# A change to a kernel

A Trainium2 kernel in raw Bass. Each change is traced through the code before it is run; then its result is given, and at the end why.

## The inputs

From the reference program:

~~~python
D_MODEL = 1024
BATCH = 1
SEQ = 256
DEPTH = 1
DEC_BATCH = 8
DEC_SEQ = 4
PAST_LEN = 2048
PAGE_SIZE = 128
D_MIX = D_MODEL
D_CONV = D_MIX // 2
D_POOL = D_MIX - D_CONV
CONV_HEADS = 8
CONV_W = 3
POOL_WINDOWS = (2, 4, 8, 16)
N_POOL_GROUPS = len(POOL_WINDOWS)
POOL_GROUP = D_POOL // N_POOL_GROUPS
POOL_BUF = max(POOL_WINDOWS) - 1
D_IN = 3 * D_CONV + D_POOL
N_EXPERTS = 32
TOP_K = 4
D_FF = D_MODEL
SWIGLU_LIMIT = 7.0
SWIGLU_ALPHA = 1.702
EPS = 1e-5
kernel_name = "hymba_conv_pool_moe_step"
_drawn_inputs = setup_inputs
def setup_inputs(seed: int = 0) -> dict:
    key = jax.random.key(seed)
    ks = jax.random.split(key, 20)
    f = jnp.float32
    n = lambda k, s, sc: jax.random.normal(k, s, f) * sc
    return {
        "x_prompt": n(ks[0], (BATCH, SEQ, D_MODEL), 1.0),
        "x_sample": n(ks[1], (DEC_BATCH, DEC_SEQ, D_MODEL), 1.0),
        "state_conv": n(ks[2], (DEPTH, DEC_BATCH, CONV_W - 1, D_CONV), 1.0),
        "state_pool": n(ks[3], (DEPTH, DEC_BATCH, POOL_BUF, D_POOL), 1.0),
        "norm_mix_g": 1.0 + n(ks[4], (DEPTH, D_MODEL), 0.01),
        "w_in": n(ks[5], (DEPTH, D_MODEL, D_IN), D_MODEL ** -0.5),
        "conv_w": n(ks[6], (DEPTH, CONV_W, D_CONV), CONV_W ** -0.5),
        "pool_w": n(ks[7], (DEPTH, N_POOL_GROUPS, POOL_GROUP, POOL_GROUP), POOL_GROUP ** -0.5),
        "pool_scale": 1.0 + n(ks[8], (DEPTH, D_POOL), 0.1),
        "w_out": n(ks[9], (DEPTH, D_MIX, D_MODEL), D_MIX ** -0.5),
        "norm_ffn_g": 1.0 + n(ks[10], (DEPTH, D_MODEL), 0.01),
        "router_w": n(ks[11], (DEPTH, D_MODEL, N_EXPERTS), D_MODEL ** -0.5),
        "router_b": n(ks[12], (DEPTH, N_EXPERTS), 0.01),
        "exp_w1": n(ks[13], (DEPTH, N_EXPERTS, D_MODEL, 2 * D_FF), D_MODEL ** -0.5),
        "exp_b1": n(ks[14], (DEPTH, N_EXPERTS, 2 * D_FF), 0.01),
        "exp_w2": n(ks[15], (DEPTH, N_EXPERTS, D_FF, D_MODEL), D_FF ** -0.5),
        "exp_b2": n(ks[16], (DEPTH, N_EXPERTS, D_MODEL), 0.01),
        "final_norm_g": 1.0 + n(ks[17], (D_MODEL,), 0.01),
    }
def setup_inputs(seed=0):
    import zlib
    import numpy as np
    out = dict(_drawn_inputs(seed))
    spreads = {}
    factors = {'router_b': 2.938, 'exp_b1': 8.0, 'exp_b2': 8.0, 'final_norm_g': 5.725}
    for name, (base, spread) in spreads.items():
        noise = np.random.default_rng([zlib.crc32(name.encode()), seed]).standard_normal(out[name].shape)
        drawn = base * np.exp(spread * noise) if base else spread * noise
        out[name] = __import__('jax').numpy.asarray(drawn.astype(out[name].dtype))
    for name, factor in factors.items():
        out[name] = (out[name] * factor).astype(out[name].dtype)
    return out
~~~

## The kernel

This version passes the check below. Parts that the changes do not touch are left out, as marked.

~~~python
from contextlib import ExitStack
import concourse.bass as bass
from concourse import mybir
F32 = mybir.dt.float32
F32R = mybir.dt.float32r
I32 = mybir.dt.int32
U32 = mybir.dt.uint32
ALU = mybir.AluOpType
ACT = mybir.ActivationFunctionType
AX = mybir.AxisListType
P = 128
BANK = 512
# ... lines 13 to 18 left out
SLOTS = 64
UNITS = 4
# ... lines 21 to 23 left out
        self.sem, self.base, self.n = sem, 0, 0
    def inc(self, instruction, by=1):
# ... lines 26 to 29 left out
def hybrid_moe_layer(nc, x_prompt, x_sample, state_conv, state_pool, norm_mix_g, w_in, conv_w,
# ... lines 31 to 33 left out
    _, NP, D = x_prompt.shape
    NB, NT, _ = x_sample.shape
    NS = NB * NT
    T = NP + NS
    DC, DPL = state_conv.shape[3], state_pool.shape[3]
    CB, PB = state_conv.shape[2], state_pool.shape[2]
    E = router_w.shape[2]
    F = exp_w2.shape[2]
    KD = D // P
    KC = DC // P
    NTILE = (T + P - 1) // P
    rows = [min(P, T - P * t) for t in range(NTILE)]
    NG = len(WINDOWS)
    PAIRS = E // 2
    HALF = PAIRS // 2
    ROUNDS = (T + SLOTS - 1) // SLOTS
    W1N = 2 * F // BANK
    YN = D // BANK
# ... lines 52 to 55 left out
    CY = CL - CB
    ctx = ExitStack()
    with ctx:
        def sb(name, shape, dt=F32):
            return ctx.enter_context(nc.sbuf_tensor(name, shape, dt))
        def sem(name):
            return ctx.enter_context(nc.semaphore(name))
# ... lines 63 to 66 left out
        x_acc = sb("x_acc", [P, NTILE, D])
        x_norm = sb("x_norm", [P, NTILE, D])
# ... lines 69 to 73 left out
        gain = sb("gain", [P, D])
        back = sb("back", [P, 2, T], F32R)
# ... lines 76 to 85 left out
        ident = sb("ident", [P, P])
        before = sb("before", [P, P], F32R)
# ... lines 88 to 97 left out
        rms = sb("rms", [P, 3, NTILE])
# ... lines 99 to 110 left out
        psum = ctx.enter_context(nc.psum_tensor("psum", [P, 8, BANK], F32))
# ... lines 112 to 115 left out
        ring_w2 = ring[:].rearrange("p u e (j n) -> p u e j n", j=4)
# ... lines 117 to 169 left out
        x_high_samples = nc.alloc_sbuf_tensor_at("x_high_samples", [P, D], F32R, offset=work_at + 4 * D)
        x_low = nc.alloc_sbuf_tensor_at("x_low", [P, NTILE, D], F32R, offset=x_norm_at)
# ... lines 172 to 177 stand in the diff
        z_conv_parts = nc.alloc_sbuf_tensor_at("z_conv_parts", [P, KC, 2 * T], F32R, offset=work_at + 4 * KC * T)
        HIGH, LOW = slice(0, T), slice(T, 2 * T)
        OUT_BLOCKS = [(k, n) for ks in (range(KC, KD), range(KC)) for n in range(YN) for k in ks]
# ... lines 181 to 190 left out
        assert last_s + NG * NS <= 6 * D + 1024
        squared = (w2_flat[:, conv_at:conv_at + D], gain[:], w2_flat[:, conv_at:conv_at + D])
        LOW_ON_DVE = (0,)
        IN_COLUMNS = (3, 1, 2, 0)
# ... lines 195 to 206 stand in the diff
        REST_ORDER = (2, 0, 1)
        FIRST_SQUARES, LAST_SQUARES = NTILE, 3 * NTILE
# ... lines 209 to 220 left out
        states_landed = sem("states_landed")
        consts_landed = sem("consts_landed")
# ... lines 223 to 228 stand in the diff
        dve_step = sem("dve_step")
        pool_step = sem("pool_step")
        consts_made = sem("consts_made")
# ... lines 232 to 236 left out
        squares = sem("squares")
# ... lines 238 to 283 left out
        counts_ready = sem("counts_ready")
        g_final_landed = sem("g_final_landed")
# ... lines 286 to 289 left out
        used = sem("used")
# ... lines 291 to 293 left out
        y_ready = sem("y_ready")
# ... lines 295 to 311 left out
        h_t_read = sem("h_t_read")
        y_high_ready = sem("y_high_ready")
        y_low_ready = sem("y_low_ready")
        spread = sem("spread")
        spread_read = sem("spread_read")
        gained = sem("gained")
        sample_gained = sem("sample_gained")
        last_added = sem("last_added")
        final_act = sem("final_act")
        final_dve = sem("final_dve")
# ... lines 322 to 338 left out
        def arrivals(h, at_unit):
            return 64 * h + {-1: -16, 0: 16, 1: 32, 2: 64}[at_unit // UNITS]
        def reg(engine, value, top):
            return value if isinstance(value, int) else engine.snap(value, min_val=0, max_val=top)
        def more_rounds(engine):
            return engine.value_load(more_i[0:1, 0:1], min_val=0, max_val=ROUNDS - 1)
        def rounds_after_first(engine, more, run):
            with engine.If(more > 0):
                with engine.Fori(1, ROUNDS) as r:
                    with engine.If(more >= r):
                        run(r)
                    engine.nop()
                engine.nop()
            engine.nop()
        @block.sync
        def _(sp):
# ... lines 355 to 385 left out
            def load_w1(pair, i, slot, first=0, end=4, signal=None):
                kk, e = divmod(i, 2)
                rows = exp_w1[0][bass.ds(pair * 2 + e, 1), kk * 4 * P:(kk + 1) * 4 * P, :]
                nc.sync.dma_start(ring_w1[:, slot, first:end],
                                  rows.rearrange("e (p j) n -> p (e j) n", j=4)[:, first:end]
                                  ).then_inc(signal or landed[slot], 16)
            def load_w2(pair, kk, e, slot):
# ... lines 393 to 398 stand in the diff
                    nc.sync.dma_start(ring_w2[:, slot, e, first:end],
                                      rows.rearrange("e (p j) n -> p (e j) n", j=4)[:, first:end]).then_inc(signal, 16)
            def load_held():
                rows = exp_w1[0][PAIRS * 2 - 4, 0:4 * P, :]
                nc.sync.dma_start(held[:], rows.rearrange("(p j) n -> p j n", j=4)[:, 0:2]).then_inc(held_landed, 16)
            def load_first(h, pair):
                for i in range(4):
                    sp.wait_ge(used, 12 * h + i - 3)
                    load_w1(pair, i, i)
            def load_period(h, b, pair, last=False, kept=False):
# ... lines 409 to 419 stand in the diff
                        for e in range(2):
                            load_w2(pair - 1, i, e, slot)
            def load_second():
                sp.wait_ge(row_used, 1)
                load_w1(1, 0, 0, 0, 1, begun_landed[0])
                for i in range(2):
                    sp.wait_ge(half_used, i + 1)
                    load_w1(1, i, i, 0 if i else 1, 2, begun_landed[i])
                for i in range(2):
                    sp.wait_ge(used, i + 1)
                    load_w1(1, i, i, 2, 4)
                for i in range(2, 4):
                    sp.wait_ge(half_used, i + 1)
                    load_w1(1, i, i, 0, 2, begun_landed[i])
                    sp.wait_ge(used, i + 1)
                    load_w1(1, i, i, 2, 4)
                for i in range(2):
                    sp.wait_ge(half_used, 5 + i)
                    load_w2(0, i, 0, i)
                    sp.wait_ge(used, 5 + i)
                    load_w2(0, i, 1, i)
            def load_last(h):
# ... lines 442 to 453 stand in the diff
                    load_last(h0)
                    load_first(h0, 0)
                    load_held()
                if isinstance(r, int):
# ... lines 458 to 464 left out
                h7 = reg(nc.sync, r * HALF + HALF - 1, ROUNDS * HALF)
# ... lines 466 to 469 left out
            for i in range(2):
                for j in range(2):
                    sp.wait_ge(w_mix_used, KD * (2 * i + j + 1))
                    load_step(i, j)
            load_held()
            sp.wait_ge(z_conv_made, 1)
            nc.sync.dma_start(gain[:], final_norm_g[None, :].to_broadcast([P, D])).then_inc(g_final_landed, 16)
            sp.wait_ge(w_mix_used, IN_BLOCKS + KD)
            load_step(2, 1)
            sp.wait_ge(last_ready, 2)
            load_step(3, 0)
            sp.wait_ge(w_mix_used, IN_BLOCKS + 2 * KD)
            load_step(2, 0)
            sp.wait_ge(x1_turned, 2 * NTILE)
            load_step(3, 1)
            pairs(0)
            sp.wait_ge(counts_ready, 1)
# ... lines 487 to 502 stand in the diff
            sp.wait_ge(cache_stored, 16 * (3 + NB))
        @block.tensor
        def _(pe):
            mm = nc.tensor.matmul
            def keep_awake(times, moving, bank=6):
                for _ in range(times):
                    mm(psum[:, bank, 0:moving.shape[-1]], ident[:], moving, start=True, stop=True)
# ... lines 510 to 515 left out
            for t in range(NTILE):
                if t == 2:
                    pe.wait_ge(vec_begun, 16)
                    nc.tensor.transpose(psum[:, 7, 0:KD], vec_rows[0:KD], ident[0:KD, 0:KD]).then_inc(front_t, 1)
# ... lines 520 to 592 left out
            def route(m):
                g = m % 2
                pe.wait_ge(x1_ready, m + 1)
                mm(psum[g * E:(g + 1) * E, 7, 0:T], router_g[:, m, :], x1_t[:, m, :], start=(m < 2), stop=(m >= KD - 2),
                   skip_group_check=True)
# ... lines 598 to 602 left out
            for i, (k, n) in enumerate(OUT_BLOCKS):
# ... lines 604 to 609 left out
                first, final = k == KC, k == KC - 1
# ... lines 611 to 655 left out
            def add_b1(h, b, banks=range(W1N)):
                pe.wait_ge(picked_b1, 2 * h + b + 1)
                for bank in banks:
                    g, e = divmod(bank, 2)
                    mm(psum[:, bank, :], pick_b1[:, e], bias_parts[:, g, :], start=True, stop=False,
                       skip_group_check=True)
            def add_b2(h, b, y_bank=4):
                pe.wait_ge(picked_b2, 2 * h + b)
                for c in range(YN):
                    own = slice(2 * E * c, 2 * E * (c + 1))
                    mm(psum[:, y_bank + c, :], pick_b2[own], bias_parts[own, 2, :], start=True, stop=False,
                       skip_group_check=True)
            def gather_half(c):
                own = slice(c * BANK, (c + 1) * BANK)
# ... lines 670 to 724 left out
            def turn_caches():
# ... lines 726 to 728 left out
                for i in range(KC):
                    own = slice(i * P, (i + 1) * P)
                    turn(psum[0:CB, CACHE_BANK, own], u_first[:, i, :])
                    turn(psum[32:32 + NB * CB, CACHE_BANK, own], u_last[:, i, :])
# ... lines 733 to 739 stand in the diff
                direct = first and isinstance(h, int)
                if j == 0:
                    if direct or (isinstance(h, int) and h + b == 1):
# ... lines 743 to 749 stand in the diff
                    if late and b == 0 and i == 1 and j == 0 and g == 1:
                        add_b1(h, b, (3,))
                    if late and b == 1 and i == 0 and j < 2 and g == 1 - j:
                        pe.wait_ge(h_ready, 1 + j)
                        add_b1(h, b, (2 + j,))
                    for c in range(2):
                        weights = held if kept and j < 2 else ring_w1[:, slot]
                        last = mm(psum[c * SLOTS:(c + 1) * SLOTS, bank, :], gathered_t[:, 4 * kk + j, e, :],
                                  weights[:, j, (2 * g + c) * BANK:(2 * g + c + 1) * BANK],
                                  start=False, stop=(kk == 1 and j == 3), skip_group_check=True)
                if j == 3:
                    last.then_inc(used, 1)
                elif direct and i + j == 0:
# ... lines 763 to 793 stand in the diff
                    pe.wait_ge(h_t_read, 4 * h + 2 * b - 1 + j)
                    if j == 0:
                        pe.wait_ge(y_low_ready, 4 * h + 2 * b - 2)
                        pe.wait_ge(back_read, 2 * h + b - 1)
                else:
                    pe.wait_ge(spread_read, 12 * h + 6 * b - 13 + j)
                z = back[:, b, t * P:t * P + rows[t]]
                mm(psum[0:rows[t], 6 + j % 2, :], z, y_high[:, c, :], start=True, stop=False)
                mm(psum[0:rows[t], 6 + j % 2, :], z, y_low[:, c, :], start=False, stop=True).then_inc(spread, 1)
            def period(h, b, first=False, spreads=True, final=False, kept=False):
                direct = first and isinstance(h, int)
                second = isinstance(h, int) and h + b == 1
# ... lines 806 to 814 left out
                for i, j in steps:
# ... lines 816 to 818 left out
                    if (i, j) == (2, 0):
                        if direct:
                            gather_right()
                        if spreads:
                            pe.wait_ge(spread_read, 12 * h + 6 * b - 6)
                        elif not first:
                            pe.wait_ge(h_t_read, 4 * h + 2 * b)
                        turn_back(h, b)
                        if direct:
                            turn_right()
                    if direct and i % 2 == 0:
# ... lines 830 to 836 stand in the diff
                    if second and (i, j) == (0, 3):
                        pe.wait_ge(gt_read, KD)
                        turn_hidden(h, b)
                    if second and (i, j) == (2, 3):
# ... lines 841 to 848 left out
                elif not final:
                    pe.wait_ge(y_low_ready, 4 * h + 2 * b - 2)
                    if second:
                        pe.wait_ge(cache_read, 1)
                    add_b2(h, b)
# ... lines 854 to 887 stand in the diff
                    pe.wait_ge(bias_step, 6)
                    pe.wait_ge(x_half_copied, NTILE)
                    add_b1(0, 0, range(3))
                    keep_awake(1, ident[:], bank=7)
                    pe.wait_ge(x_norm_ready, NTILE)
                    pe.wait_ge(place_ready, 1)
                    gather_first(0)
                    pe.wait_ge(most_read, 1)
                    gather_first(1)
                else:
                    finish(reg(nc.tensor, r * HALF - 1, ROUNDS * HALF), h0)
                    pe.wait_ge(spread_read, 12 * h0)
                    gather(h0, 0)
                    turn_gathered(h0, 0)
                period(h0, 0, first=True, spreads=False)
                period(h0, 1, spreads=False)
                with nc.tensor.Fori(1, HALF - 1) as m:
# ... lines 905 to 919 stand in the diff
            nc.scalar.dma_start(x_acc[:, 1, :], x_prompt[0][P:2 * P, :]).then_inc(x_landed[1], 16)
            nc.scalar.dma_start(vec_rows[G_MIX:G_MIX + KD, :],
                                norm_mix_g[0].rearrange("(k c) -> k c", c=P)).then_inc(vec_begun, 16)
            nc.scalar.dma_start(x_acc[0:NS, 2, :], x_sample.rearrange("b t d -> (b t) d")).then_inc(x_landed[2], 16)
# ... lines 924 to 977 left out
            for i in range(3 + NB):
# ... lines 979 to 981 left out
                if i < 9:
# ... lines 983 to 985 left out
                    else:
                        if q == 1:
                            act.wait_ge(bias_high_ready, part + 1)
                        own = slice(2 * E * (q - 1), 2 * E * (q - 1) + E)
# ... lines 990 to 1023 left out
            for i, t in enumerate(REST_ORDER):
                act.wait_ge(x1_turned, NTILE + 1 + i)
                A(permuted(high_of(t)[:, BANK:D]), natural(psum[0:rows[t], TURNED_BANKS[1][t], :]), ACT.Copy,
                  scale=rms[0:rows[t], 1, t:t + 1]).then_inc(x_norm_ready, 1)
            for t in REST_ORDER:
                act.wait_ge(x_norm_ready, t + 1)
                A(high_of(t)[:, 0:BANK], x_norm[0:rows[t], t, 0:BANK], ACT.Copy).then_inc(x_high_made, 1)
            act.wait_ge(x_high_made, 1)
            A(x_low[NS:2 * NS, 2, :], high_of(2).bitcast(F32), ACT.Copy).then_inc(x_high_made, 1)
            def copy_gathered(h, b):
                for i, c in enumerate(gather_order(h, b)):
                    act.wait_ge(g_ready, 4 * h + 2 * b + i - 1)
                    A(gathered_rows[:, c * BANK:(c + 1) * BANK], psum[:, 6 + c, :], ACT.Copy).then_inc(g_read, 1)
            def copy_gathered_t(h, b):
                for c in range(2):
# ... lines 1039 to 1048 stand in the diff
                for at_row, n in ((0, CB), (32, NB * CB), (64, PB), (96, NS)):
                    last = A(cache_rows[at_row:at_row + n], psum[at_row:at_row + n, CACHE_BANK, :], ACT.Copy)
                last.then_inc(cache_read, 1)
# ... lines 1052 to 1059 left out
            def sigmoids(h, b):
                for c in range(2):
                    act.wait_ge(gate_ready, 4 * h + 2 * b + c + 1)
                    A(sig[:, c, :], gate_act[:, c, :], ACT.Sigmoid, scale=SWIGLU_ALPHA).then_inc(sig_ready, 1)
            def high_y(h, b, at_used, y_bank=4):
                for c in range(YN):
                    if c < YN - 1:
                        act.wait_ge(y_ready, 2 * h + b)
                    else:
                        act.wait_ge(used, at_used)
                    A(y_high[:, c, :], psum[:, y_bank + c, :], ACT.Copy, scale=gate_of[:, 1 - b:2 - b]).then_inc(y_high_ready, 1)
            def period(h, b, first=False, final=False):
                if not first:
                    copy_hidden_t(h, b)
# ... lines 1074 to 1079 stand in the diff
                if not first:
                    act.wait_ge(back_read, 2 * h + b)
                    if isinstance(h, int) and h + b == 1:
# ... lines 1083 to 1089 stand in the diff
                h0 = reg(nc.scalar, r * HALF, ROUNDS * HALF)
                if isinstance(r, int):
                    copy_first(2)
                    copy_first(3)
                    act.wait_ge(right_ready, 1)
                    A(gathered_rows[:, BANK:D], psum[:, 7, :], ACT.Copy).then_inc(right_read, 1)
                    act.wait_ge(right_t_ready, 1)
                    for k in range(4):
                        gain_gathered(4 + k, psum[:, 7, k * P:(k + 1) * P]).then_inc(first_read, 1)
                else:
                    finish(h0)
                    copy_gathered(h0, 0)
                    copy_gathered_t(h0, 0)
                period(h0, 0, first=True)
                period(h0, 1)
                with nc.scalar.Fori(1, HALF - 1) as m:
                    h = reg(nc.scalar, r * HALF + m, ROUNDS * HALF)
                    period(h, 0)
                    period(h, 1)
                h7 = reg(nc.scalar, r * HALF + HALF - 1, ROUNDS * HALF)
                period(h7, 0)
                period(h7, 1, final=True)
            round_of(0)
            act.wait_ge(counts_ready, 1)
            more = more_rounds(nc.scalar)
# ... lines 1115 to 1142 stand in the diff
            step = Counter(dve_step)
            def then(ins):
                step.inc(ins)
# ... lines 1146 to 1170 left out
            def pick_w1(pair):
                for c in range(2):
                    own = slice(2 * E * c, 2 * E * (c + 1))
# ... lines 1174 to 1251 left out
            for w in range(3):
                for j in range(KC):
                    wcol = vecs[:, CONV_W + KC * w + j:CONV_W + KC * w + j + 1]
                    src = u_pad[:, j, w:w + CY]
# ... lines 1256 to 1284 left out
            for i in range(3):
                dve.wait_ge(bias_high_ready, i + 1)
                for q in (1, 3):
                    own = slice(E * q, E * (q + 1))
# ... lines 1289 to 1297 left out
            def own(table, pair):
# ... lines 1299 to 1346 left out
            def add_spread(h, b, j):
                c, t = divmod(j, NTILE)
                dve.wait_ge(spread, 12 * h + 6 * b - 11 + j)
                V.tensor_tensor(x_acc[0:rows[t], t, c * BANK:(c + 1) * BANK],
                                x_acc[0:rows[t], t, c * BANK:(c + 1) * BANK],
                                psum[0:rows[t], 6 + j % 2, :], ALU.add).then_inc(spread_read, 1)
# ... lines 1353 to 1370 left out
            def low_y(h, b, y_bank=4):
                for c in range(YN):
                    dve.wait_ge(y_high_ready, 4 * h + 2 * b - 1 + c)
                    V.scalar_tensor_tensor(out=y_low[:, c, :], in0=psum[:, y_bank + c, :], scalar=gate_of[:, 1 - b:2 - b],
                                           in1=y_high[:, c, :].bitcast(F32), op0=ALU.mult,
                                           op1=ALU.subtract).then_inc(y_low_ready, 1)
            def period(h, b, pair, first=False, spreads=True, final=False):
# ... lines 1378 to 1397 left out
                if not first:
                    V.tensor_copy(pick_b2[:], picked(pair - 1)).then_inc(picked_b2, 1)
                activate(h, b, 12 * h + (8 if b else 4 if first else 2))
                if final:
                    dve.wait_ge(used, 12 * h + 9)
# ... lines 1403 to 1420 stand in the diff
                    finish(h0)
                    pick_w1(0)
                    V.tensor_scalar(slot_id[:], slot_id[:], float(SLOTS), None, ALU.add).then_inc(slot_step, 1)
# ... lines 1424 to 1426 left out
                if isinstance(r, int):
# ... lines 1428 to 1432 left out
                    V.tensor_copy(more_i[:], more_f[:]).then_inc(counts_ready, 1)
                    V.tensor_copy(place[NS:2 * NS, 2], place[0:NS, 2].bitcast(F32))
                    V.tensor_copy(rank[NS:2 * NS, 2, 0:E], rank[0:NS, 2, 0:E])
                    for i, t in enumerate(REST_ORDER):
                        dve.wait_ge(x_norm_ready, NTILE + 1 + i)
                        V.scalar_tensor_tensor(
# ... lines 1439 to 1441 left out
                            op0=ALU.mult, op1=ALU.subtract).then_inc(x_low_made, 1)
# ... lines 1443 to 1450 left out
                h7 = reg(nc.vector, r * HALF + HALF - 1, ROUNDS * HALF)
                period(h7, 0, PAIRS - 2)
                period(h7, 1, PAIRS - 1, final=True)
            round_of(0)
# ... lines 1455 to 1472 stand in the diff
            G = nc.gpsimd
            G.memset(ident[:], 0.0)
            G.memset(ones[:].bitcast(F32), 1.0).then_inc(pool_step, 1)
# ... lines 1476 to 1488 left out
            def first_rms():
                pool.wait_ge(squares, FIRST_SQUARES)
                step.inc(G.tensor_scalar(rms[:, 0, :], sumsq[:, 0, :], 1.0 / D, EPS, ALU.mult, ALU.add))
                pool.wait_ge(pool_step, step.now())
                G.tensor_tensor(rms[:, 0, :], rms[:, 0, :], half[:], ALU.pow).then_inc(rms_ready, 1)
# ... lines 1494 to 1501 left out
            for c, (k, n) in enumerate(OUT_BLOCKS, IN_BLOCKS):
                cols = slice(n * BANK, (n + 1) * BANK)
                pool.wait_ge(w_high_ready, c + 1)
                G.tensor_tensor(w_out_low[:, k, cols], w_out_sb[:, k, cols], high_buffer(c).bitcast(F32),
                                ALU.subtract).then_inc(w_low_ready, 1)
# ... lines 1507 to 1516 stand in the diff
          "pool_scale", "w_out", "norm_ffn_g", "router_w", "router_b", "exp_w1", "exp_b1", "exp_w2",
          "exp_b2", "final_norm_g"]
def kernel(**inputs):
# ... lines 1520 to 1528 left out
    xp, xs, sc, sp = (inputs[n].shape for n in ("x_prompt", "x_sample", "state_conv", "state_pool"))
# ... lines 1530 to 1535 left out
~~~

## The check

Each version is built for the chip and then run in the instruction-level simulator with its race detector on. The run must end, and the outputs must be finite and agree with the reference within bounds. A version can fail by a data race, a semaphore race, a deadlock, NaN or inf, wrong values, a read of memory that it has not written, or a refusal by the build. The simulator fills memory that was never written with NaN and refuses most reads of bytes that still belong to an earlier tile.

## Change 1, to the kernel above

~~~diff
--- before.py
+++ after.py
@@ -172,6 +172,7 @@
         gathered_t = work[:, 4, :].rearrange("p (k e n) -> p k e n", k=KD, e=2)
         gathered_rows = work[:, 7, :]
         h_t = work[:, 5, :].rearrange("p (k e n) -> p k e n", k=KD, e=2)
+        h_t_last = gathered_t
         y_high = nc.alloc_sbuf_tensor_at("y_high", [P, YN, BANK], F32R, offset=work_at + 4 * 6 * D)
         y_low = nc.alloc_sbuf_tensor_at("y_low", [P, YN, BANK], F32R, offset=work_at + 4 * 7 * D)
         z_conv = flat_h[:, 0:KC * T].rearrange("p (k n) -> p k n", k=KC)
@@ -195,12 +196,12 @@
         IN_BANKS = (4, 0, 4, 0)
         def mix_bank(m):
             return (m + KC) % KD
-        FINAL_DVE = ((0, 0), (2, 1), (0, 1))
-        FINAL_ACT = ((1, 0), (1, 1), (2, 0))
-        LAST_BANKS = (6, 7, 2, 3, 4, 5)
-        LAST_ADDS = (0, 1, 3, 4, 5)
-        LAST_ORDER = (0, 2, 1, 3, 4, 5)
-        GAINED = ((1, 0), (1, 1))
+        LAST_BANKS = (2, 3, 4, 6, 7, 5)
+        LAST_SEEDS = (0, 1, 3, 4)
+        LAST_ORDER = (0, 1, 2, 5, 3, 4)
+        FINAL_DVE = (3, 4, 5)
+        FINAL_ACT = (0, 1, 2)
+        GAINED_DVE = (0, 1)
         FIRST_BANKS = (7, 3, 6, 4)
         CACHE_BANK = 5
         TURNED_BANKS = ((0, 1, 2), (4, 5, 6))
@@ -223,6 +224,7 @@
         landed = [sem(f"landed{u}") for u in range(UNITS)]
         half_landed = [sem(f"half_landed{u}") for u in range(UNITS)]
         third_landed = sem("third_landed")
+        w1_half_landed = sem("w1_half_landed")
         held_landed = sem("held_landed")
         bias_landed = sem("bias_landed")
         stored = sem("stored")
@@ -393,6 +395,12 @@
                 rows = exp_w2[0][bass.ds(pair * 2 + e, 1), kk * 4 * P:(kk + 1) * 4 * P, :]
                 nc.sync.dma_start(ring[:, slot, e, :],
                                   rows.rearrange("e (p j) n -> p (e j n)", j=4)).then_inc(landed[slot], 16)
+            def load_w2_columns(pair, kk, slot, c, first, end, signal):
+                own = slice(c * BANK, (c + 1) * BANK)
+                for e in range(2):
+                    rows = exp_w2[0][bass.ds(pair * 2 + e, 1), kk * 4 * P:(kk + 1) * 4 * P, own]
+                    nc.sync.dma_start(ring_w2[:, slot, e, first:end, own],
+                                      rows.rearrange("e (p j) n -> p (e j) n", j=4)[:, first:end]).then_inc(signal, 16)
             def load_w2_rows(pair, kk, slot, first, end, signal):
                 for e in range(2):
                     rows = exp_w2[0][bass.ds(pair * 2 + e, 1), kk * 4 * P:(kk + 1) * 4 * P, :]
@@ -409,11 +417,16 @@
                 first = 4 if b else -2
                 for i in range(4):
                     sp.wait_ge(used, 12 * h + first + i - 3)
-                    load_w1(pair, i, (first + i) % UNITS, first=2 if kept and i == 0 else 0)
+                    slot = (first + i) % UNITS
+                    if last and i == 3:
+                        load_w1(pair, i, slot, 0, 2, w1_half_landed)
+                        load_w1(pair, i, slot, 2, 4)
+                    else:
+                        load_w1(pair, i, slot, first=2 if kept and i == 0 else 0)
                 for i in range(2):
                     sp.wait_ge(used, 12 * h + first + 4 + i - 3)
                     slot = (first + 4 + i) % UNITS
-                    if last and i == 1:
+                    if last:
                         load_w2_rows(pair - 1, i, slot, 0, 2, half_landed[slot])
                         load_w2_rows(pair - 1, i, slot, 2, 4, landed[slot])
                     else:
@@ -442,12 +455,13 @@
                 for i in range(2):
                     slot = (i - 2) % UNITS
                     sp.wait_ge(used, 12 * h - 2 + i - 3)
-                    load_w2_rows(PAIRS - 1, i, slot, 0, 2, half_landed[slot])
                     if i == 0:
+                        load_w2_rows(PAIRS - 1, i, slot, 0, 2, half_landed[slot])
                         load_w2_rows(PAIRS - 1, i, slot, 2, 4, landed[slot])
                     else:
-                        load_w2_rows(PAIRS - 1, i, slot, 2, 3, third_landed)
-                        load_w2_rows(PAIRS - 1, i, slot, 3, 4, landed[slot])
+                        load_w2_columns(PAIRS - 1, i, slot, 0, 0, 4, half_landed[slot])
+                        load_w2_columns(PAIRS - 1, i, slot, 1, 0, 2, third_landed)
+                        load_w2_columns(PAIRS - 1, i, slot, 1, 2, 4, landed[slot])
             def pairs(r):
                 h0 = reg(nc.sync, r * HALF, ROUNDS * HALF)
                 if not isinstance(r, int):
@@ -487,16 +501,17 @@
             more = more_rounds(nc.sync)
             rounds_after_first(nc.sync, more, pairs)
             load_last(reg(nc.sync, more * HALF + HALF, ROUNDS * HALF))
-            def store_half(t, n):
-                own = slice(n * BANK, (n + 1) * BANK)
+            def store_half(j):
+                c, t = divmod(j, NTILE)
+                own = slice(c * BANK, (c + 1) * BANK)
                 nc.sync.dma_start(y_prompt[0][t * P:(t + 1) * P, own], x_norm[:, t, own]).then_inc(stored, 16)
+            sp.wait_ge(final_act, 1)
+            store_half(FINAL_ACT[0])
             sp.wait_ge(final_dve, 1)
-            store_half(0, 0)
-            sp.wait_ge(final_act, 1)
-            store_half(1, 0)
-            sp.wait_ge(final_act, 2)
-            store_half(1, 1)
+            store_half(FINAL_DVE[0])
             sp.wait_ge(final_dve, 2)
+            store_half(FINAL_DVE[1])
+            sp.wait_ge(final_dve, 3)
             sp.wait_ge(final_act, 3)
             nc.sync.dma_start(y_sample.rearrange("b t d -> (b t) d"), x_norm[0:NS, 2, :]).then_inc(stored, 16)
             sp.wait_ge(stored, 16 * 6)
@@ -733,7 +748,7 @@
                     turn(psum[64:64 + PB, CACHE_BANK, own], v_first[:, i, :])
                     last = turn(psum[96:96 + NS, CACHE_BANK, own], v_last[:, i, :])
                 last.then_inc(cache_ready, 1)
-            def first_product(h, b, i, j, first=False, late=False, kept=False):
+            def first_product(h, b, i, j, first=False, late=False, kept=False, halves=False):
                 kk, e = divmod(i, 2)
                 at_unit = i if first else (4 if b else -2) + i
                 slot = at_unit % UNITS
@@ -743,7 +758,9 @@
                         pe.wait_ge(begun_landed[slot], 16 * (b + 1 if i else 2 * b + 1))
                     if kept:
                         pe.wait_ge(held_landed, 2 * h + 2)
-                if j == (2 if direct or kept else 0):
+                    if halves:
+                        pe.wait_ge(w1_half_landed, 2 * h + 2)
+                if j == (2 if direct or kept or halves else 0):
                     pe.wait_ge(landed[slot], arrivals(h, at_unit))
                 for g in range(2):
                     bank = 2 * g + e
@@ -763,31 +780,49 @@
                     last.then_inc(row_used, 1)
                 elif j == 1 and isinstance(h, int) and (direct or (h + b == 1 and i < 2)):
                     last.then_inc(half_used, 1)
-            def second_product(h, b, at_unit, i, h8=None, thirds=False, y_bank=4, between=None):
+            def second_product(h, b, at_unit, i):
                 slot = at_unit % UNITS
-                whole = 64 * h if at_unit < 0 else arrivals(h, at_unit)
-                pe.wait_ge(h_t_read, 4 * h + 2 * b )
-                if h8 is None:
-                    pe.wait_ge(landed[slot], whole)
+                pe.wait_ge(h_t_read, 4 * h + 2 * b)
+                pe.wait_ge(landed[slot], arrivals(h, at_unit))
                 for j in range(4):
-                    if h8 is not None and j == 0:
-                        pe.wait_ge(half_landed[slot], 4 * h8)
-                    if thirds and j == 2:
-                        pe.wait_ge(third_landed, 4 * h8)
-                    if h8 is not None and j == (3 if thirds else 2):
-                        pe.wait_ge(landed[slot], whole)
                     for c in range(YN):
                         for e in range(2):
-                            last = mm(psum[e * SLOTS:(e + 1) * SLOTS, y_bank + c, :], h_t[:, 4 * i + j, e, :],
+                            last = mm(psum[e * SLOTS:(e + 1) * SLOTS, 4 + c, :], h_t[:, 4 * i + j, e, :],
                                       ring_w2[:, slot, e, j, c * BANK:(c + 1) * BANK],
                                       start=False, stop=(i == 1 and j == 3), skip_group_check=True)
                         if i == 1 and j == 3 and c < YN - 1:
                             last.then_inc(y_ready, 1)
                     if j == 3:
                         last.then_inc(used, 1)
-                    if between is not None and j >= 1:
-                        between(2 * j - 2)
-                        between(2 * j - 1)
+            def half_product(h8, hidden, slot, i, a, y_bank):
+                if a == 0:
+                    pe.wait_ge(half_landed[slot], 4 * h8)
+                else:
+                    pe.wait_ge(landed[slot], 64 * h8)
+                for j in (2 * a, 2 * a + 1):
+                    for c in range(YN):
+                        for e in range(2):
+                            last = mm(psum[e * SLOTS:(e + 1) * SLOTS, y_bank + c, :], hidden[:, 4 * i + j, e, :],
+                                      ring_w2[:, slot, e, j, c * BANK:(c + 1) * BANK],
+                                      start=False, stop=(i == 1 and j == 3), skip_group_check=True)
+                        if i == 1 and j == 3 and c < YN - 1:
+                            last.then_inc(y_ready, 1)
+                if a == 1:
+                    last.then_inc(used, 1)
+            def last_unit(h8):
+                for c in range(YN):
+                    for j in range(4):
+                        if c == 0 and j == 0:
+                            pe.wait_ge(half_landed[3], 4 * h8)
+                        if c == 1 and j == 0:
+                            pe.wait_ge(third_landed, 4 * h8)
+                        if c == 1 and j == 2:
+                            pe.wait_ge(landed[3], 64 * h8)
+                        for e in range(2):
+                            last = mm(psum[e * SLOTS:(e + 1) * SLOTS, c, :], h_t_last[:, 4 + j, e, :],
+                                      ring_w2[:, 3, e, j, c * BANK:(c + 1) * BANK],
+                                      start=False, stop=(j == 3), skip_group_check=True)
+                    last.then_inc(y_ready if c == 0 else used, 1)
             def spread_tile(h, b, j):
                 c, t = divmod(j, NTILE)
                 if j < 2:
@@ -830,7 +865,8 @@
                         pe.wait_ge(first_read, 2 * i + j + 1)
                     if second and i % 2 == 0:
                         pe.wait_ge(gt_read, 2 * i + j + 1)
-                    first_product(h, b, i, j, first, late=direct or second, kept=kept and i == 0)
+                    first_product(h, b, i, j, first, late=direct or second, kept=kept and i == 0,
+                                  halves=final and i == 3)
                     if spreads and (i, j) in ((0, 1), (0, 3), (1, 1)):
                         spread_tile(h, b, 4 * i + j - 1)
                         spread_tile(h, b, 4 * i + j)
@@ -854,34 +890,58 @@
                     second_product(h, b, 8 if b else 2, 0)
                     turn_gathered(h + b, 1 - b)
                     second_product(h, b, 9 if b else 3, 1)
-            def last_tile(h8, j, bank, start):
+            def seed(j):
                 c, t = divmod(j, NTILE)
-                z = back[:, 1, t * P:t * P + rows[t]]
+                mm(psum[0:rows[t], LAST_BANKS[j], :], ident[0:rows[t], 0:rows[t]],
+                   x_acc[0:rows[t], t, c * BANK:(c + 1) * BANK], start=True, stop=False)
+            def last_tile(b, j, bank, start, stop):
+                c, t = divmod(j, NTILE)
+                z = back[:, b, t * P:t * P + rows[t]]
                 mm(psum[0:rows[t], bank, :], z, y_high[:, c, :], start=start, stop=False)
-                mm(psum[0:rows[t], bank, :], z, y_low[:, c, :], start=False, stop=True).then_inc(spread, 1)
+                return mm(psum[0:rows[t], bank, :], z, y_low[:, c, :], start=False, stop=stop)
             def finish(h7, h8, end=False):
                 pe.wait_ge(y_low_ready, 4 * h7)
                 add_b2(h7, 1)
-                second_product(h7, 1, 8, 0)
-                second_product(h7, 1, 9, 1, h8)
+                pe.wait_ge(h_t_read, 4 * h7 + 2)
+                half_product(h8, h_t, 0, 0, 0, 4)
+                half_product(h8, h_t, 0, 0, 1, 4)
                 pe.wait_ge(back_read, 2 * h8)
                 turn_hidden(h8, 0)
+                half_product(h8, h_t, 1, 1, 0, 4)
+                if end:
+                    seed(0)
+                    seed(1)
+                half_product(h8, h_t, 1, 1, 1, 4)
                 add_b2(h8, 0, y_bank=0)
-                second_product(h8, 0, -2, 0, h8, y_bank=0, between=lambda j: spread_tile(h8, 0, j))
-                second_product(h8, 0, -1, 1, h8, thirds=True, y_bank=0)
-                pe.wait_ge(spread_read, 12 * h8 - 6)
+                pe.wait_ge(h_t_read, 4 * h8)
                 if end:
-                    keep_awake(1, ident[:])
-                    mm(psum[0:NS, LAST_BANKS[2], :], ident[0:NS, 0:NS], x_acc[0:NS, 2, 0:BANK], start=True, stop=False)
-                for j in range(YN * NTILE):
-                    if j % NTILE == 0:
-                        pe.wait_ge(y_low_ready, 4 * h8 + j // NTILE - 1)
-                    if end:
-                        last_tile(h8, j, LAST_BANKS[j], start=(j != 2))
-                    else:
+                    seed(3)
+                    seed(4)
+                half_product(h8, h_t_last, 2, 0, 0, 0)
+                if end:
+                    pe.wait_ge(y_low_ready, 4 * h8 - 2)
+                    for j in LAST_SEEDS:
+                        last_tile(0, j, LAST_BANKS[j], start=False, stop=False)
+                    for j in (2, 5):
+                        last_tile(0, j, LAST_BANKS[j], start=True, stop=False)
+                else:
+                    for j in range(YN * NTILE):
+                        spread_tile(h8, 0, j)
+                half_product(h8, h_t_last, 2, 0, 1, 0)
+                last_unit(h8)
+                if end:
+                    for n, j in enumerate(LAST_ORDER):
+                        if n % NTILE == 0:
+                            pe.wait_ge(y_low_ready, 4 * h8 - 1 + n // NTILE)
+                        last_tile(1, j, LAST_BANKS[j], start=False, stop=True).then_inc(spread, 1)
+                else:
+                    pe.wait_ge(spread_read, 12 * h8 - 6)
+                    for j in range(YN * NTILE):
+                        if j % NTILE == 0:
+                            pe.wait_ge(y_low_ready, 4 * h8 - 1 + j // NTILE)
                         if j >= 2:
                             pe.wait_ge(spread_read, 12 * h8 - 7 + j)
-                        last_tile(h8, j, 6 + j % 2, start=True)
+                        last_tile(1, j, 6 + j % 2, start=True, stop=True).then_inc(spread, 1)
             def round_of(r):
                 h0 = reg(nc.tensor, r * HALF, ROUNDS * HALF)
                 if isinstance(r, int):
@@ -905,15 +965,25 @@
                     h = reg(nc.tensor, r * HALF + m, ROUNDS * HALF)
                     period(h, 0)
                     period(h, 1)
+                more = None
+                if isinstance(r, int):
+                    pe.wait_ge(counts_ready, 1)
+                    more = more_rounds(nc.tensor)
                 h7 = reg(nc.tensor, r * HALF + HALF - 1, ROUNDS * HALF)
                 period(h7, 0, kept=True)
                 period(h7, 1, final=True)
-            round_of(0)
-            pe.wait_ge(counts_ready, 1)
-            more = more_rounds(nc.tensor)
-            rounds_after_first(nc.tensor, more, round_of)
-            finish(reg(nc.tensor, more * HALF + HALF - 1, ROUNDS * HALF),
-                   reg(nc.tensor, more * HALF + HALF, ROUNDS * HALF), end=True)
+                return more
+            more = round_of(0)
+            with nc.tensor.If(more < 1):
+                finish(HALF - 1, HALF, end=True)
+            with nc.tensor.Else():
+                with nc.tensor.Fori(1, ROUNDS) as r:
+                    with nc.tensor.If(more >= r):
+                        round_of(r)
+                    nc.tensor.nop()
+                finish(reg(nc.tensor, more * HALF + HALF - 1, ROUNDS * HALF),
+                       reg(nc.tensor, more * HALF + HALF, ROUNDS * HALF), end=True)
+            nc.tensor.nop()
         @block.scalar
         def _(act):
             A = nc.scalar.activation
@@ -1039,10 +1109,10 @@
                     act.wait_ge(gt_ready, 4 * h + 2 * b + c - 1)
                     for k in range(4):
                         gain_gathered(4 * c + k, psum[:, 6 + c, k * P:(k + 1) * P]).then_inc(gt_read, 1)
-            def copy_hidden_t(h, b):
+            def copy_hidden_t(h, b, hidden=h_t):
                 for c in range(2):
                     act.wait_ge(h_t_ready, 4 * h + 2 * b + c - 1)
-                    A(h_t[:, :, c, :].rearrange("p (a j) n -> p a j n", a=2),
+                    A(hidden[:, :, c, :].rearrange("p (a j) n -> p a j n", a=2),
                       psum[:, 6 + c, :].rearrange("p (j a n) -> p a j n", j=4, a=2), ACT.Copy).then_inc(h_t_read, 1)
             def copy_caches():
                 act.wait_ge(cache_ready, 1)
@@ -1074,6 +1144,8 @@
                 if isinstance(h, int) and h + b == 1:
                     copy_caches()
                 sigmoids(h, b)
+                if final:
+                    copy_hidden_t(h, b + 1, h_t_last)
                 if not final:
                     copy_gathered(h + b, 1 - b)
                     copy_gathered_t(h + b, 1 - b)
@@ -1083,7 +1155,6 @@
                         act.wait_ge(cache_stored, 16 * (3 + NB))
                     high_y(h, b, 12 * h + (10 if b else 4))
             def finish(h8):
-                copy_hidden_t(h8, 0)
                 act.wait_ge(back_read, 2 * h8)
                 high_y(h8, 0, 12 * h8, y_bank=0)
             def round_of(r):
@@ -1115,28 +1186,30 @@
             rounds_after_first(nc.scalar, more, round_of)
             h8 = reg(nc.scalar, more * HALF + HALF, ROUNDS * HALF)
             finish(h8)
-            for j in LAST_ORDER:
+            for n, j in enumerate(LAST_ORDER):
                 c, t = divmod(j, NTILE)
                 own = (slice(0, rows[t]), t, slice(c * BANK, (c + 1) * BANK))
-                if j in LAST_ADDS:
-                    act.wait_ge(last_added, LAST_ADDS.index(j) + 1)
+                if t == 2:
+                    act.wait_ge(last_added, c + 1)
                     src = x_acc[own]
                 else:
-                    act.wait_ge(spread, 12 * h8 - 5 + j)
-                    src = psum[0:NS, LAST_BANKS[j], :]
+                    act.wait_ge(spread, 12 * h8 - 11 + n)
+                    src = psum[:, LAST_BANKS[j], :]
                 total = sumsq_right[0:rows[t], t:t + 1] if c else sumsq[0:rows[t], 2, t:t + 1]
                 A(work[0:rows[t], t, c * BANK:(c + 1) * BANK], src, ACT.Square, scale=D ** -0.5,
                   accum_out=total).then_inc(squares, 1)
             act.wait_ge(rms_ready, 4)
-            for i, (t, n) in enumerate(FINAL_ACT):
-                if (t, n) in GAINED:
+            for i, j in enumerate(FINAL_ACT):
+                c, t = divmod(j, NTILE)
+                if j in GAINED_DVE:
                     act.wait_ge(gained, i + 1)
                 else:
                     act.wait_ge(sample_gained, 1)
-                own = (slice(0, rows[t]), t, slice(n * BANK, (n + 1) * BANK))
+                own = (slice(0, rows[t]), t, slice(c * BANK, (c + 1) * BANK))
                 A(x_norm[own], x_norm[own], ACT.Copy, scale=rms[0:rows[t], 2, t:t + 1]).then_inc(final_act, 1)
-            act.wait_ge(final_dve, len(FINAL_DVE))
-            nc.scalar.dma_start(y_prompt[0][0:P, BANK:2 * BANK], x_norm[:, 0, BANK:2 * BANK]).then_inc(stored, 16)
+                if i == 1:
+                    act.wait_ge(final_act, 2)
+                    nc.scalar.dma_start(y_prompt[0][t * P:(t + 1) * P, own[2]], x_norm[own]).then_inc(stored, 16)
         @block.vector
         def _(dve):
             V = nc.vector
@@ -1403,18 +1476,26 @@
                     V.tensor_copy(pick_b2[:], picked(PAIRS - 1)).then_inc(picked_b2, 1)
                 if not first:
                     low_y(h, b)
-            def finish(h8, end=False):
+            def finish(h8):
                 for j in range(YN * NTILE):
                     add_spread(h8, 0, j)
                 low_y(h8, 0, y_bank=0)
-                for j in LAST_ADDS if end else range(YN * NTILE):
-                    if not end:
-                        add_spread(h8, 1, j)
-                        continue
-                    c, t = divmod(j, NTILE)
-                    dve.wait_ge(spread, 12 * h8 - 5 + j)
-                    own = x_acc[0:rows[t], t, c * BANK:(c + 1) * BANK]
-                    V.tensor_tensor(own, own, psum[0:rows[t], LAST_BANKS[j], :], ALU.add).then_inc(last_added, 1)
+                for j in range(YN * NTILE):
+                    add_spread(h8, 1, j)
+            def last_place(j):
+                c, t = divmod(j, NTILE)
+                return slice(0, rows[t]), t, slice(c * BANK, (c + 1) * BANK)
+            def finish_last(h8):
+                low_y(h8, 0, y_bank=0)
+                for j in (2, 5):
+                    dve.wait_ge(spread, 12 * h8 - 11 + LAST_ORDER.index(j))
+                    own = last_place(j)
+                    V.tensor_tensor(x_acc[own], x_acc[own], psum[0:NS, LAST_BANKS[j], :], ALU.add).then_inc(last_added, 1)
+                dve.wait_ge(g_final_landed, 16)
+                for j in GAINED_DVE:
+                    dve.wait_ge(spread, 12 * h8 - 11 + LAST_ORDER.index(j))
+                    own = last_place(j)
+                    V.tensor_tensor(x_norm[own], psum[:, LAST_BANKS[j], :], gain[own[0], own[2]], ALU.mult).then_inc(gained, 1)
             def round_of(r):
                 h0 = reg(nc.vector, r * HALF, ROUNDS * HALF)
                 if not isinstance(r, int):
@@ -1455,18 +1536,15 @@
             dve.wait_ge(counts_ready, 1)
             more = more_rounds(nc.vector)
             rounds_after_first(nc.vector, more, round_of)
-            finish(reg(nc.vector, more * HALF + HALF, ROUNDS * HALF), end=True)
-            dve.wait_ge(g_final_landed, 16)
-            dve.wait_ge(squares, FIRST_SQUARES + LAST_ORDER.index(2) + 1)
-            V.tensor_tensor(x_norm[0:NS, 2, 0:BANK], psum[0:NS, LAST_BANKS[2], :], gain[0:NS, 0:BANK],
-                            ALU.mult).then_inc(sample_gained, 1)
+            finish_last(reg(nc.vector, more * HALF + HALF, ROUNDS * HALF))
             dve.wait_ge(squares, LAST_SQUARES)
             V.scalar_tensor_tensor(out=rms[:, 2, :], in0=sumsq[:, 2, :], scalar=EPS, in1=sumsq_right[:],
                                    op0=ALU.add, op1=ALU.add).then_inc(rms_ready, 1)
             dve.wait_ge(rms_ready, 4)
-            for t, n in FINAL_DVE:
-                own = (slice(0, rows[t]), t, slice(n * BANK, (n + 1) * BANK))
-                V.scalar_tensor_tensor(out=x_norm[own], in0=x_acc[own], scalar=rms[0:rows[t], 2, t:t + 1],
+            for j in FINAL_DVE:
+                own = last_place(j)
+                src = x_acc[own] if own[1] == 2 else psum[:, LAST_BANKS[j], :]
+                V.scalar_tensor_tensor(out=x_norm[own], in0=src, scalar=rms[own[0], 2, own[1]:own[1] + 1],
                                        in1=gain[own[0], own[2]], op0=ALU.mult, op1=ALU.mult).then_inc(final_dve, 1)
         @block.gpsimd
         def _(pool):
@@ -1507,10 +1585,9 @@
             pool.wait_ge(mean_ready, 1)
             G.tensor_tensor(rms[:, 1, :], rms[:, 1, :], half[:], ALU.pow).then_inc(rms_ready, 1)
             pool.wait_ge(g_final_landed, 16)
-            for t, n in GAINED:
-                pool.wait_ge(last_added, LAST_ADDS.index(NTILE * n + t) + 1)
-                own = (slice(0, rows[t]), t, slice(n * BANK, (n + 1) * BANK))
-                G.tensor_tensor(x_norm[own], x_acc[own], gain[own[0], own[2]], ALU.mult).then_inc(gained, 1)
+            pool.wait_ge(last_added, 1)
+            G.tensor_tensor(x_norm[0:NS, 2, 0:BANK], x_acc[0:NS, 2, 0:BANK], gain[0:NS, 0:BANK],
+                            ALU.mult).then_inc(sample_gained, 1)
             pool.wait_ge(rms_ready, 3)
             G.tensor_tensor(rms[:, 2, :], rms[:, 2, :], half[:], ALU.pow).then_inc(rms_ready, 1)
 INPUTS = ["x_prompt", "x_sample", "state_conv", "state_pool", "norm_mix_g", "w_in", "conv_w", "pool_w",
~~~

### Trace

1. The hunks in order.
- `h_t_last = gathered_t` aliases `work[:, 4, :]`.
- `LAST_BANKS = (2, 3, 4, 6, 7, 5)`, with new seed, order and final lists.
- New semaphore `w1_half_landed`; new `load_w2_columns`.
- `load_period(last)`: w1 unit 3 and both w2 units split in halves.
- `load_last`: slot 3 split by columns.
- SP stores reordered on `final_act` and `final_dve`.
- `first_product` waits on `w1_half_landed`.
- `half_product`, `last_unit`, `seed` added; PE `finish` rebuilt on banks 0 to 7; `more` read earlier; If/Else.
- ACT: `copy_hidden_t(h, b + 1, h_t_last)` moves into the final period; squares read PSUM on `spread`.
- DVE: `finish_last`; final scaling reads PSUM.
- Pool: one gain on `last_added`.

2. Numbers. T = 288, rows = (128, 128, 32), HALF = 8; with `more` = 0, h7 = 7, h8 = 8. j maps to (c, t, bank): 0 (0,0,2), 1 (0,1,3), 2 (0,2,4), 3 (1,0,6), 4 (1,1,7), 5 (1,2,5).

3. DMA counts. `w1_half_landed` gains 16 per round; the wait `2 * h + 2` is 16 at h = 7 and 32 at h = 15. In the last period `first` = 4, so the w2 slots are 0 and 1; each gives 32 to `half_landed` and 32 to `landed`, matching `4 * h8` = 32. `landed[0]` total is unchanged, and `arrivals(7, 8)` = 512 = `64 * h8`. Slot 3: `half_landed[3]` 32, `third_landed` 32, `landed[3]` 32, as `last_unit` waits. The counts agree.

4. `used` and `y_ready`. Units 0, 1, 2 increment `used` at `a == 1`, `last_unit` at c = 1: four, as before. `y_ready` rises once at slot 1 (j = 3, c = 0) and once in `last_unit`: two, as before.

5. `spread` at the end. `spread_tile(h, b, j)` produces the value `12h + 6b - 11 + j`, from `add_spread`. The final period (7, 1) ends at 84 + 6 - 11 + 5 = 84. In the end path only the six `LAST_ORDER` tiles increment: 85 to 90, for j = 0, 1, 2, 5, 3, 4. The waits `12 * h8 - 11 + n` are 85 to 90. These match.

6. ACT order and deadlock. `copy_hidden_t(7, 2)` waits `h_t_ready` 28 + 4 - 1 = 31 and 32, the values of the old `(8, 0)` call. PE issues `turn_hidden(h8, 0)` before the slot 1 unit, so it does not need ACT's `high_y(7, 1)`, which waits `used >= 94`. Does PE's `back_read >= 16` need an ACT line behind the moved copy? ACT's own wait in period (7, 1) is for 15 and its `finish` only waits for 16; the incrementing line is left out.

7. `h_t_last` overwrite of `gathered_t`. ACT writes after `h_t_ready`, raised by `turn_hidden`, which follows all first products on PE; matmuls complete in program order per the Trainium skill, PSUM page. `h_t_read >= 32` precedes the first read. The next round's `copy_gathered_t` waits `gt_ready`, issued after `finish`. Ordered.

8. Seeds. `seed(0)`, `seed(1)` write banks 2, 3 and read `x_acc`. The last writes to `x_acc` are the `add_spread(7, 1, j)` adds; the final period waits `spread_read >= 12*7 + 6 - 6` = 84 at step (2, 0), which covers all of them. Banks 2, 3 were last read by `activate`, whose lines are left out; `turn_hidden` consumes its output, and the `turn_hidden` wait is left out too. `seed(3)`, `seed(4)` in banks 6, 7 follow `h_t_read >= 32`. Banks 4, 5 are rewritten after `y_low_ready >= 30`, the second `low_y(7, 1)` (28 + 2 - 1 + 1 = 30), which itself follows `high_y`. Each start clears only its own bank.

9. `y_high` reuse. ACT's `high_y(8, 0)` writes `y_high[:, 0]` after `y_ready >= 16` from `last_unit`, which follows the `last_tile(0, ...)` reads on PE. `y_low` follows through `y_high_ready`. In `LAST_ORDER`, n = 0..2 use c = 0 under wait 31; n = 3..5 (j = 5, 3, 4) use c = 1 under wait 32. Correct.

10. Values. Seeded tiles hold x + spread(b=0) + spread(b=1). Tiles 2, 5 hold both spreads and DVE adds `x_acc`. Stores: j = 0 (SP, `final_act` 1), 3, 4 (SP), 1 (ACT), sample after `final_dve` 3 and `final_act` 3, plus the count 6 as before: old four SP stores and one ACT store, new the same five.

11. Banks 2 and 3, two readers. Does anything separate ACT's square from DVE's gain? ACT: `act.wait_ge(spread, 85)`, then Square reads `psum[:, 2, :]`; at 86 it reads bank 3. DVE in `finish_last`: j = 2 waits 87 and adds from bank 4; j = 5 waits 88 and adds from bank 5; then for j = 0 waits `spread >= 85`, already met, and reads `psum[:, 2, :]`; j = 1 reads bank 3. No DVE wait on `squares` precedes these reads. The removed block had exactly that guard: `dve.wait_ge(squares, FIRST_SQUARES + LAST_ORDER.index(2) + 1)` before its PSUM read. In the other direction ACT's n = 0, 1 wait only on `spread`; `last_added` is waited on from n = 2, and `gained` much later. Both engines read all 128 partitions of the same banks with no order between them. The Trainium skill, PSUM page, states that a ScalarE read with a VectorE read on one bank and quadrant is a collision, reads against reads included. The missing edge holds on every schedule; overlap in time is likely avoided for bank 2, since DVE first does two adds, and closer for bank 3.

12. PE against those readers. Bank 2 takes no PE write after value 85, bank 3 none after 86; the later writes go to 4, 5, 6, 7. Banks 4, 5 are read by DVE alone at 87, 88. Banks 6, 7: ACT squares at 89, 90; DVE's final scaling waits `squares >= LAST_SQUARES` = 9 first, so that pair is ordered.

13. Remaining places. Pool reads `x_acc` and `gain` in SBUF after `last_added >= 1`, legal for GpSimd. Each new DVE op has one PSUM input. `seed` is the fp32 identity matmul form of the removed line, now with 128 rows, followed by float32r matmuls into the same bank. PE reads `more_i` after `counts_ready`, raised early in DVE's round 0. `finish(HALF - 1, HALF)` passes integers; `gather_order`-type integer cases printed test `h + b == 1` or `first`, neither met at 7 or 8. Same-engine: DVE's j = 5 final read of `x_acc` follows `squares` 9, which follows `last_added` 2.

14. Weighing. Counts, values and stores close. The one open fault is step 11: ACT and DVE read banks 2 and 3 with no semaphore between them, where the previous code carried such a wait and the new code keeps it for banks 6, 7 only. No earlier fault appears in the printed lines. The forecast is a PSUM bank conflict reported as a data race near the end of the run; a pass needs the detector to tolerate two unordered readers.

Verdict before the run: it fails with a data race (chance of passing: 27 in 100).

### Result

The version failed with a data race.

~~~text
PsumBankConflict: PSUM bank conflict (core 0): DVE READ(psum) and the earlier Activation READ(psum) both use PSUM bank 2, partitions 0-31, and nothing orders them: the earlier instruction is Activation instruction #371 and engine DVE is only synchronized with Activation instructions through #370.
Prior Instruction I-4705 : ACT Activation wait:S[spread]>=R[Activation_tmp_4702] out=[dt.float32@work_set:[[8192, 128], [1, 512]], dt.float32@sumsq_set+6:[[9, 128], [1, 1]]] in=[dt.float32@psum_set+1024:[[4096, 128], [1, 512]], 0, 0.03125, 0] func=ActivationFunctionType.Square  update:S[squares]++1
Current Instruction I-5875 : DVE TensorTensor wait:S[spread]>=R[DVE_tmp_5872] out=[dt.float32@x_norm_set:[[3072, 128], [1, 512]]] in=[dt.float32@psum_set+1024:[[4096, 128], [1, 512]], dt.float32@gain_set:[[1024, 128], [1, 512]]] op=AluOpType.mult  update:S[gained]++1
~~~

## Trying a fix

Step 11 found this fault: DVE I-5875 is the `GAINED_DVE` multiply for j = 0 and Activation I-4705 the Square, both in PSUM bank 2. A wait on `squares` per tile must order them, and bank 3 needs the same, so it goes inside the loop.

~~~diff
--- before.py
+++ after.py
@@ -1494,4 +1494,5 @@
                 dve.wait_ge(g_final_landed, 16)
                 for j in GAINED_DVE:
+                    dve.wait_ge(squares, FIRST_SQUARES + LAST_ORDER.index(j) + 1)
                     dve.wait_ge(spread, 12 * h8 - 11 + LAST_ORDER.index(j))
                     own = last_place(j)
~~~

`FIRST_SQUARES` is 3, so DVE waits for `squares` 4 before bank 2 and 5 before bank 3, the counts after ACT's first two squares. Those squares wait only on `spread`, and the two adds that raise `last_added` come before the new waits, so no cycle forms. Banks 6 and 7 already wait for 9. What remains is a fault after this point that the stop hid, in the final scaling or the stores; the printed lines show none. Chance of passing: 86 in 100.

The patched version passed the check.

The run confirms that the added wait closes the conflict on banks 2 and 3 and that nothing behind it failed; the patched version was not run on a chip. It cures the fault. The kept `spread` wait is already met once `squares` is reached, so replacing it would do as well. The patch gives up the overlap of each gain with the Square on its own bank.

## Why change 1 failed

The deciding rule comes from the Trainium skill, PSUM — Partial Sum Buffer: two engines on one bank and quadrant at once collide, reads against reads included. Before the change a DVE wait on `squares` protected the one bank of the last tiles that both engines read. On a chip, overlapping reads would raise `PSUM_COLLISION` and return mostly wrong data; whether they overlap in time was not run.

The trace in hindsight. The forecast was right, and by the real cause. Step 11 decided it and named the removed `squares` wait. The result settles step 14's doubt: the detector refuses two unordered PSUM reads by two engines on one bank and quadrant. Step 6 (`back_read`) and step 8 (`activate`, the `turn_hidden` wait) rested on left-out lines; the patched version leaves that code unchanged and passed, which clears them in the simulator only. Step 11's remark on overlap in time was a guess, not run. The bank 3 gap it named was not reported by the failing run, which stopped at bank 2; the patched version orders it too, with a wait for 5 at j = 1.

To carry over. When a change moves ScalarE and VectorE readers from SBUF to PSUM, list the readers of each bank and quadrant and check that one is ordered after the other's completion, by a wait on its count or by a chain of waits; a shared wait on the matmul's semaphore orders neither against the other.
